# A change to a kernel

A Trainium2 kernel in raw Bass. Each change is traced through the code before it is run; then its result is given, and at the end why.

## The inputs

From the reference program:

~~~python
D_MODEL = 1024
BATCH = 1
SEQ = 1024
DEPTH = 1
GRID_W = 64
CTX_LEN = 256
D_MIX = 1024
D_FOURIER = 256
N_FOURIER_GROUPS = 4
FOURIER_GROUP = D_FOURIER // N_FOURIER_GROUPS
HEAD_DIM = 64
N_NA_HEADS = 12
D_NA = N_NA_HEADS * HEAD_DIM
NA_ROWS_MAX = 8
NA_COLS = 16
ROPE_THETA = 10000.0
N_GROUPS = 4
EXPERTS_PER_GROUP = 8
N_EXPERTS = N_GROUPS * EXPERTS_PER_GROUP
TOP_K = 2
D_EXPERT = 512
MOE_BLOCK = 128
N_MOD = 6
D_IN_PROJ = D_FOURIER + 3 * D_NA
EPS = 1e-6
kernel_name = "hymba_fnet_natten_hmoe_dit"
_drawn_inputs = setup_inputs
def setup_inputs(seed: int = 0) -> dict:
    key = jax.random.key(seed)
    ks = jax.random.split(key, 20)
    f32 = jnp.float32
    nrm = lambda k, shape, s: jax.random.normal(k, shape, f32) * s
    return {
        "x": nrm(ks[0], (BATCH, SEQ, D_MODEL), 1.0),
        "c": nrm(ks[1], (BATCH, D_MODEL), 1.0),
        "ctx": nrm(ks[2], (BATCH, CTX_LEN, D_MODEL), 1.0),
        "c_ctx": nrm(ks[3], (D_MODEL,), 1.0),
        "w_ada": nrm(ks[4], (DEPTH, D_MODEL, N_MOD * D_MODEL), 0.5 * D_MODEL ** -0.5),
        "b_ada": nrm(ks[5], (DEPTH, N_MOD * D_MODEL), 0.02),
        "g_norm1": 1.0 + nrm(ks[6], (DEPTH, D_MODEL), 0.05),
        "w_in": nrm(ks[7], (DEPTH, D_MODEL, D_IN_PROJ), D_MODEL ** -0.5),
        "w_fmix": nrm(ks[8], (DEPTH, D_FOURIER, D_FOURIER), D_FOURIER ** -0.5),
        "rpb": nrm(ks[9], (DEPTH, N_NA_HEADS, 2 * NA_ROWS_MAX - 1, 2 * NA_COLS - 1), 0.2),
        "g_out": 1.0 + nrm(ks[10], (DEPTH, D_MIX), 0.05),
        "w_out": nrm(ks[11], (DEPTH, D_MIX, D_MODEL), D_MIX ** -0.5),
        "g_norm2": 1.0 + nrm(ks[12], (DEPTH, D_MODEL), 0.05),
        "w_router_group": nrm(ks[13], (DEPTH, D_MODEL, N_GROUPS), D_MODEL ** -0.5),
        "w_router_expert": nrm(ks[14], (DEPTH, D_MODEL, N_EXPERTS), D_MODEL ** -0.5),
        "w_gate": nrm(ks[15], (DEPTH, N_EXPERTS, D_MODEL, D_EXPERT), D_MODEL ** -0.5),
        "w_up": nrm(ks[16], (DEPTH, N_EXPERTS, D_MODEL, D_EXPERT), D_MODEL ** -0.5),
        "w_down": nrm(ks[17], (DEPTH, N_EXPERTS, D_EXPERT, D_MODEL), D_EXPERT ** -0.5),
        "g_final": 1.0 + nrm(ks[18], (D_MODEL,), 0.05),
    }
def setup_inputs(seed=0):
    import zlib
    import numpy as np
    out = dict(_drawn_inputs(seed))
    spreads = {}
    factors = {'g_norm1': 3.441, 'rpb': 3.594, 'g_out': 3.268, 'g_norm2': 2.883}
    for name, (base, spread) in spreads.items():
        noise = np.random.default_rng([zlib.crc32(name.encode()), seed]).standard_normal(out[name].shape)
        drawn = base * np.exp(spread * noise) if base else spread * noise
        out[name] = __import__('jax').numpy.asarray(drawn.astype(out[name].dtype))
    for name, factor in factors.items():
        out[name] = (out[name] * factor).astype(out[name].dtype)
    return out
~~~

## The kernel

This version passes the check below. Parts that the changes do not touch are left out, as marked.

~~~python
from contextlib import ExitStack
import numpy as np
import concourse.bass as bass
from concourse import mybir
F32 = mybir.dt.float32
F32R = mybir.dt.float32r
BF16 = mybir.dt.bfloat16
I32 = mybir.dt.int32
ALU = mybir.AluOpType
ACT = mybir.ActivationFunctionType
AX = mybir.AxisListType
P = 128
D = 1024
KD = D // P
N = 1024
NT = N // P
# ... lines 17 to 19 left out
NH = 12
HP = NH // 2
# ... lines 22 to 43 left out
MIX_ORDER = [2, 3, 4, 5, 6, 7, 0, 1]
EARLY = 4
# ... lines 46 to 61 left out
class Arrays:
    def __init__(self, d):
        self.vecs, self.w_ada, self.x_nat, self.x_perm, self.ctx = d["vecs"], d["w_ada"], d["x_nat"], d["x_perm"], d["ctx"]
        self.w_chunks, self.w_fmix, self.w_out, self.w_router, self.bias = d["w_chunks"], d["w_fmix"], d["w_out"], d["w_router"], d["bias"]
        self.w_gate, self.w_up, self.w_down, self.g_final = d["w_gate"], d["w_up"], d["w_down"], d["g_final"]
        self.ident, self.chan, self.dft, self.rope, self.ropeq = d["ident"], d["chan"], d["dft"], d["rope"], d["ropeq"]
        self.before, self.route_c = d["before"], d["route_c"]
# ... lines 69 to 79 left out
def first_tiles(nc, m, a, s):
    with ExitStack() as stack:
# ... lines 82 to 95 left out
        with nc.Block(no_gpsimd_drain=True) as block:
# ... lines 97 to 242 left out
def project(nc, m, a, s):
    VC, QC0, FC = 3, 3, 3 + HP
    ITEMS = [10] * VC + [5] * HP + [4]
    FIRST = [sum(ITEMS[:c]) for c in range(len(ITEMS) + 1)]
    with ExitStack() as stack:
# ... lines 248 to 260 left out
        acc = [s.home[:, b * D:(b + 1) * D] for b in range(2)]
# ... lines 262 to 295 left out
        with nc.Block(no_gpsimd_drain=True) as block:
            @block.sync
            def _(sp):
# ... lines 299 to 334 left out
                for p in range(HP):
# ... lines 336 to 343 left out
                store_keys(HP - 1)
# ... lines 345 to 349 left out
                sp.wait_ge(plain_out, 16 * HP)
                for w in range(2):
                    sp.wait_ge(turned_out[w], 16 * HP)
                    sp.wait_ge(context_out[w], 16 * (HP // 2))
# ... lines 354 to 376 left out
            def _(act):
# ... lines 378 to 394 left out
                def split(q):
                    c = q // 2
                    wait_weights(act, s, c)
                    if q % 2 == 0 and c >= 2:
                        act.wait_ge(done, FIRST[c - 1])
                    if q % 2 == 1:
                        act.wait_ge(half_used, c)
                    act.activation(half_chunk(s, s.w_high2, q), raw_half(s, q), ACT.Copy).then_inc(s.half_high, 1)
# ... lines 403 to 475 left out
                for p in range(HP):
# ... lines 477 to 490 left out
                act.wait_ge(roped[1], HP)
# ... lines 492 to 496 left out
            def _(dve):
# ... lines 498 to 517 left out
                def split(q):
                    dve.wait_ge(s.half_high, q + 1)
                    dve.tensor_tensor(half_chunk(s, s.w_low2, q), raw_half(s, q), half_chunk(s, s.w_high2, q), ALU.subtract).then_inc(s.half_low, 1)
# ... lines 521 to 538 left out
                def modulation_out(j):
                    dve.wait_ge(modsum, j + 1)
                    if j == 2:
                        c.step(dve.tensor_tensor(tmp[:], p_m[:, 0:KD], s.vcol[:, 32:40], ALU.add))
                        dve.scalar_tensor_tensor(s.scale2[:], tmp[:], 1.0, s.vcol[:, 72:80], ALU.add, ALU.mult).then_inc(modmoved, 1)
                    else:
                        dst = {0: s.gate1, 1: s.shift2, 3: s.gate2}[j]
# ... lines 546 to 583 left out
                for p in range(HP):
# ... lines 585 to 598 left out
                rope_of(HP - 1, 1)
            @block.tensor
            def _(pe):
# ... lines 602 to 648 left out
                    if u >= 2:
                        pe.wait_ge(four_moved, u - 1)
                    dst = p_f[u % 2]
                    if u < AB:
                        for c in range(2):
                            last = pe.matmul(dst[:, c * DF:(c + 1) * DF], chan[:, c, :], fmix[:, u, :], start=True, stop=True)
                    elif u < G:
                        i = u - AB
                        pe.wait_ge(folded, 11)
                        rows = slice(i * P, (i + 1) * P)
                        for c in range(2):
                            pe.matmul(dst[:, 0:DF], plus[:, c, rows], ab[:, c, 0:DF], start=(c == 0), stop=(c == 1))
                        for c in range(2):
                            last = pe.matmul(dst[:, DF:], minus[:, c, rows], ab[:, c, DF:], start=(c == 0), stop=(c == 1 and i > 0))
                        if i == 0:
                            for c in range(2):
                                last = pe.matmul(dst[:, DF:], middle[:, c, :], ab[:, c, 0:DF], start=False, stop=(c == 1))
                    else:
                        i = u - G
                        pe.wait_ge(four_moved, G)
                        pe.wait_ge(dft_in[i % 2], 16 * (i // 2 + 1))
                        for n in range(NT // 2):
                            for c in range(2):
                                last = pe.matmul(dst[:, 0:DF], dft[i % 2][:, n, c, :], gg[:, n, c * DF:(c + 1) * DF],
                                                 start=(n + c == 0), stop=(n == NT // 2 - 1 and c == 1))
                    last.then_inc(four, 1)
                value(0, 0)
                value(0, 1)
                turn(1)
                turn(2)
                for g in range(1, 5):
                    value(0, 2 * g)
                    value(0, 2 * g + 1)
                    if g + 2 < 5:
                        turn(g + 2)
                for i in range(NT + 2):
                    value(1, i)
                modulation_sum(0)
                pe.wait_ge(fm_in, 32)
                for u in range(AB):
                    fourier(u)
                for i in range(NT + 2):
                    value(2, i)
                    if i == 5:
                        modulation_sum(1)
                for p in range(HP):
                    c = QC0 + p
                    for g in range(4):
                        channels(c, g, g // 2, slice((g % 2) * 512, (g % 2 + 1) * 512))
                        if g == 2 and p in (0, 2):
                            modulation_sum(2 + p // 2)
                    channels(c, 4, 1, slice(N, N + L))
                for i in range(4):
                    channels(FC, i, i // 2, slice((i % 2) * 512, (i % 2 + 1) * 512))
                for u in range(AB, G + NT):
                    fourier(u)
def attention(nc, m, a, s):
    TILES = tile_order()
    STEPS = HP * NT
    with ExitStack() as stack:
        t = Mem(nc, stack)
        head = lambda b, first, n: s.heads[b][:, first:first + n]
        qp, qr, kr = ([head(b, w * N, N) for b in range(2)] for w in range(3))
        kc = [head(b, 3 * N, L) for b in range(2)]
# ... lines 713 to 718 stand in the diff
        rsum = [t.sb(f"rsum{b}", [P, 2]) for b in range(2)]
        rinv, spread = [t.sb(f"rinv{b}", [P, 2]) for b in range(2)], [s.spread[:, b * P:(b + 1) * P] for b in range(2)]
        p_s = t.ps("p_s", [P, 3 * 512])
        p_t = t.ps("p_tr", [P, 3 * 512])
        p_o = [t.ps(f"p_o{b}", [P, 512]) for b in range(2)]
        v_in, tab_in, zeroed, c_in = s.v_in, [t.sem(f"tab_in{g}") for g in range(2)], t.sem("zeroed"), t.sem("c_in3")
        scored, biased, exped, inverted, turned, pt_act, pt_dve, weighted, normed, squared, summed = (t.sem(n) for n in (
            "scored", "biased", "exped", "inverted", "turned", "pt_act", "pt_dve", "weighted", "normed3", "squared3", "summed3"))
        def spots(n):
            half, j = TILES[n % NT]
# ... lines 729 to 735 stand in the diff
                    load_bias(sp, a, table[:, i, :], hp, i, tab_in[i // 4])
                sp.dma_start(s.vctx[:], a.v_rows[N:N + L, :].rearrange("(c p) n -> p c n", p=P)).then_inc(c_in, 16)
# ... lines 738 to 747 stand in the diff
                        sp.wait_ge(biased, 2 * max(n + 1, 3))
                        tables(hp + 1, i)
                    if i == 0 and 0 < hp and hp + 1 < HP:
                        load_pair(sp, a, s, hp + 1)
                    if i in (3, 5, 7) and hp + 1 < HP:
                        sp.wait_ge(weighted, n - 1)
                        load_values(sp, a, s, hp + 1, (i - 3) // 2)
# ... lines 755 to 760 stand in the diff
            @block.gpsimd
            def _(pool):
                pool.memset(table[:, :, LOC:LOC + L], 0.0).then_inc(zeroed, 1)
                pool.memset(s.acc, 0.0).then_inc(zeroed, 1)
                pool.wait_ge(zeroed, 2)
                def add_squares(hp, g):
                    u = 2 * hp + g
                    pool.wait_ge(squared, NT + u + 1)
                    if u >= 1:
                        pool.wait_ge(summed, u)
                    part = s.acc.rearrange("p (h n) -> p h n", h=2)[:, :, 2 * g * P:2 * (g + 1) * P]
                    pool.tensor_tensor(part, part, square.rearrange("p (h n) -> p h n", h=2), ALU.add).then_inc(summed, 1)
# ... lines 773 to 778 stand in the diff
                    act.wait_ge(turned, 2 * n + 1)
                    if n >= 2:
                        act.wait_ge(weighted, n - 1)
                    act.activation(probt[n % 2][:, 0:512], p_t[:, 0:512], ACT.Copy).then_inc(pt_act, 1)
                def square_pair(hp, g):
                    u = 2 * hp + g
                    part = nat_part(hp, g)
                    act.wait_ge(normed, 4 * (u + 1))
                    if u >= 1:
# ... lines 788 to 794 stand in the diff
                    act.wait_ge(squared, i)
                    act.activation(square[:, 0:DF], s.fout[:, i, :], ACT.Square, scale=DF ** -0.5, accum_out=s.ss[:, 0, i:i + 1]).then_inc(squared, 1)
                for n in range(STEPS + 2):
                    if 1 <= n <= STEPS:
                        move_turned(n - 1)
                    if n < STEPS:
                        for h in range(2):
                            act.wait_ge(biased, 2 * n + h + 1)
                            act.activation(prob[n % 2][:, h, :], prob[n % 2][:, h, :], ACT.Exp, bias=top[n % 2][:, h:h + 1], scale=-1.0,
                                           accum_out=rsum[n % 2][:, h:h + 1]).then_inc(exped, 1)
                    if n >= 6 and (n - 2) % 4 == 0:
                        u = (n - 2) // 4 - 1
                        square_pair(u // 2, u % 2)
                    if n in SPLIT_AT:
                        split(SPLIT_AT[n])
                square_pair(HP - 1, 1)
            @block.vector
            def _(dve):
                c = s.chain.on(dve)
                def bias(n):
                    hp, i = divmod(n, NT)
                    dve.wait_ge(scored, 2 * n + 2)
                    if n >= 2:
                        dve.wait_ge(turned, 2 * (n - 1))
                    for h in range(2):
                        if hp == 0 and i == 0 and h == 0:
                            dve.wait_ge(s.first_in, 64)
                        elif hp == 0 and i == 2 and h == 0:
                            dve.wait_ge(zeroed, 2)
                            dve.wait_ge(tab_in[0], 64)
                        elif i % 4 == 0 and h == 0:
                            dve.wait_ge(tab_in[i // 4], 128 * (hp + 1) - (64 if i == 0 else 0))
                        bias_tile = s.first_bias[i] if hp == 0 and i < 2 else table[:, i, :]
                        scores = p_s[:, P:P + KEYS] if h == 0 else p_s[:, P + KEYS:P + 2 * KEYS]
                        terms = bias_tile[:, 0:KEYS] if h == 0 else bias_tile[:, LOC:LOC + KEYS]
                        dve.tensor_tensor_reduce(prob[n % 2][:, h, :], scores, terms, -1.0, -LOWEST, ALU.add, ALU.min,
                                                 top[n % 2][:, h:h + 1]).then_inc(biased, 1)
                def move_turned(n):
                    dve.wait_ge(turned, 2 * n + 2)
                    if n >= 2:
                        dve.wait_ge(weighted, n - 1)
                        dve.wait_ge(normed, n - 1)
                    dve.tensor_copy(probt[n % 2][:, 512:2 * KEYS + P], p_t[:, 512:2 * KEYS + P]).then_inc(pt_dve, 1)
                def invert(n):
                    dve.wait_ge(exped, 2 * n + 2)
                    c.step(dve.reciprocal(rinv[n % 2][:], rsum[n % 2][:]))
                    dve.tensor_copy(spread[n % 2].rearrange("p (h d) -> p h d", h=2),
                                    rinv[n % 2][:].unsqueeze(2).to_broadcast([P, 2, HD])).then_inc(inverted, 1)
                def normalise(n):
                    hp, i, half, j = spots(n)
                    dve.wait_ge(weighted, n + 1)
                    dve.wait_ge(pt_dve, n + 1)
                    dve.tensor_tensor(s.nat[:, hp, i * P:(i + 1) * P], p_o[n % 2][:, 0:P], probt[n % 2][:, 2 * KEYS:2 * KEYS + P],
                                      ALU.mult).then_inc(normed, 1)
                def split(i):
                    k = MIX_ORDER[i]
                    dve.wait_ge(s.half_high, WO_FIRST + i + 1)
                    dve.scalar_tensor_tensor(s.wo_low[i][:], s.wo_raw[i], s.vcol[:, 80 + k:81 + k], s.wo_high[i][:],
                                             ALU.mult, ALU.subtract).then_inc(s.half_low, 1)
                for n in range(STEPS + 2):
                    if n < STEPS:
                        bias(n)
                    if 1 <= n <= STEPS:
                        move_turned(n - 1)
# ... lines 859 to 932 left out
def mix_and_route(nc, m, a, s):
    with ExitStack() as stack:
        t = Mem(nc, stack)
        home = lambda first, n: s.arena[:, first * 512:(first + n) * 512]
        gate1, scale2, shift2 = s.raw[1][:, 0:D], s.raw[1][:, D:2 * D], home(18, 2)
# ... lines 938 to 943 left out
        before, ones_b = t.sb("before", [P, P], BF16), t.sb("ones_b", [P, P], BF16)
# ... lines 945 to 977 left out
        with nc.Block(no_gpsimd_drain=True) as block:
            @block.sync
            def _(sp):
                def latents(i):
                    if i >= EARLY:
                        sp.wait_ge(s.half_low, WO_FIRST + i + 1)
                    sp.dma_start(s.x1[:, i, :], a.x_perm[i * P:(i + 1) * P, :]).then_inc(x_in[i % 2], 16)
                def row(j, dst):
                    sp.dma_start(dst, a.vec_rows[j:j + 1, :].to_broadcast([P, D])).then_inc(s.first_in, 16)
                latents(0)
                row(0, gate1)
                row(1, scale2)
                row(2, shift2)
# ... lines 991 to 1008 left out
            def _(pool):
# ... lines 1010 to 1014 left out
                c.step(pool.tensor_tensor(wrs[:], wr[:], s.scale2[:].unsqueeze(2).to_broadcast([P, KD, NG + NE]), ALU.mult))
# ... lines 1016 to 1018 left out
                                       digits[:, 2 * NT * d:2 * NT * (d + 1)].unsqueeze(2).to_broadcast([P, 2 * NT, NE]), ALU.mult).then_inc(coded, 1)
                pool.wait_ge(listed_ok, 2)
                for b in range(2):
                    pool.wait_ge(h_out[b], 16 * NT // 2)
                for n in range(2):
                    gather(pool, a, s, n)
                pool.wait_ge(coded, 2)
            @block.scalar
            def _(act):
                def nat_part(n, b):
                    return s.nat[:, 3 * b:3 * b + 3, n * P:(n + 1) * P]
                def high(n):
                    if n >= 2:
                        act.wait_ge(mixed, n - 1)
                    for b in range(2):
                        act.activation(nt_high[n % 2][:, 3 * b:3 * b + 3, :], nat_part(n, b), ACT.Copy).then_inc(split_high, 1)
                def high_f(n):
                    act.wait_ge(turned, run_f(n))
                    if n >= 2:
                        act.wait_ge(mixed, n - 1)
                    act.activation(nt_high[n % 2][:, HP:KD, :], p_r[:, 0:2 * P].rearrange("p (k q) -> p k q", k=2), ACT.Copy).then_inc(split_high, 1)
                def split(i):
                    k = MIX_ORDER[i]
                    act.wait_ge(s.wo_in, 16 * (KD + 3))
                    act.activation(s.wo_high[i][:], s.wo_raw[i], ACT.Copy, scale=s.vcol[:, 80 + k:81 + k]).then_inc(s.half_high, 1)
                def norm_x(n):
                    act.wait_ge(added, 2 * (n + 1))
                    act.wait_ge(rooted2, 2 * n)
                    act.activation(junk[:], s.x1[:, n, :], ACT.Square, accum_out=ss[:, 2, n:n + 1]).then_inc(rooted2, 1)
                    act.wait_ge(rooted2, 2 * n + 1)
                    act.activation(root[:, 2, n:n + 1], ss[:, 2, n:n + 1], ACT.Sqrt, scale=1.0 / D, bias=epsb[:, 0:1]).then_inc(rooted2, 1)
                def store_x(n):
                    act.wait_ge(scaled2, n + 1)
                    act.dma_start(a.h_rows[n * P:(n + 1) * P, :], xrow[n % 2][:]).then_inc(h_out[n % 2], 16)
                def move_x(n):
                    act.wait_ge(turned, run_x(n, 0))
                    if n >= 2:
                        act.wait_ge(logits, n)
                    act.activation(xt[n % 2][:, 0:4, :], p_t[0][:].rearrange("p (k q) -> p k q", k=4), ACT.Copy).then_inc(t_act, 1)
                high(0)
                for i in range(EARLY, KD):
                    split(i)
                act.wait_ge(pool_ok, 4)
                act.wait_ge(sums_ok, 2)
                act.activation(root[:, 0:2, :], ss[:, 0:2, :], ACT.Sqrt, bias=epsb[:, 0:1]).then_inc(rooted, 1)
                high_f(0)
                high(1)
                high_f(1)
                for n in range(NT):
                    norm_x(n)
                    if n + 2 < NT:
                        high(n + 2)
                    move_x(n)
                    if n + 2 < NT:
                        high_f(n + 2)
                    store_x(n)
                act.wait_ge(exps_in, 1)
                act.activation(gdif[:], gdif[:], ACT.Exp).then_inc(exps, 1)
                act.wait_ge(exps_in, 2)
                act.activation(wexp[:], wexp[:], ACT.Exp).then_inc(exps, 1)
                for b in range(2):
                    act.wait_ge(h_out[b], 16 * NT // 2)
            @block.vector
            def _(dve):
# ... lines 1083 to 1091 stand in the diff
                    step(tt(ratio[:], rstd[:, 1, :], ss[:, 1, :], ALU.mult))
                    step(tt(ratio[:], ratio[:], rstd[:, 0, :], ALU.mult))
                def scale_f(n):
                    ts(s.fout[:, n, :], s.fout[:, n, :], ratio[:, n:n + 1], None, ALU.mult).then_inc(scaled, 1)
                def low(n):
                    for b in range(2):
                        dve.wait_ge(split_high, 3 * n + b + 1)
                        tt(nt_low[n % 2][:, 3 * b:3 * b + 3, :], s.nat[:, 3 * b:3 * b + 3, n * P:(n + 1) * P],
                           nt_high[n % 2][:, 3 * b:3 * b + 3, :], ALU.subtract).then_inc(split_low, 1)
                def low_f(n):
                    dve.wait_ge(split_high, 3 * n + 3)
                    tt(nt_low[n % 2][:, HP:KD, :], p_r[:, 0:2 * P].rearrange("p (k q) -> p k q", k=2), nt_high[n % 2][:, HP:KD, :],
                       ALU.subtract).then_inc(split_low, 1)
                def split(i):
                    k = MIX_ORDER[i]
                    dve.wait_ge(s.half_high, WO_FIRST + i + 1)
                    stt(s.wo_low[i][:], s.wo_raw[i], s.vcol[:, 80 + k:81 + k], s.wo_high[i][:], ALU.mult, ALU.subtract).then_inc(s.half_low, 1)
                def residual(n):
                    dve.wait_ge(mixed, n + 1)
                    if n == 0:
                        dve.wait_ge(s.first_in, 112)
                    x1 = s.x1[:, n, :]
                    if n >= 1:
                        dve.wait_ge(added, 2 * n)
                    stt(gated.rearrange("p (c n) -> p c n", c=2), p_y[n % 2][:], rstd[:, 1, n:n + 1],
                        gate1.rearrange("p (c n) -> p c n", c=2), ALU.mult, ALU.mult).then_inc(added, 1)
                    dve.wait_ge(added, 2 * n + 1)
                    dve.wait_ge(x_in[n % 2], 16 * (n // 2 + 2))
                    tt(x1, x1, gated, ALU.add).then_inc(added, 1)
                def norm_x(n):
                    one = slice(n, n + 1)
                    dve.wait_ge(rooted2, 2 * (n + 1))
                    step(dve.reciprocal(rstd[:, 2, one], root[:, 2, one]))
                    newton(dve, c, rstd[:, 2, one], ss[:, 2, one], tmp[:, 2, one], D, n=1)
                    if n >= 2:
                        dve.wait_ge(h_out[n % 2], 16 * (n // 2))
                    if n == 0:
                        dve.wait_ge(s.first_in, 112)
                    x = xrow[n % 2]
                    step(stt(x[:], s.x1[:, n, :], rstd[:, 2, one], scale2, ALU.mult, ALU.mult))
                    tt(x[:], x[:], shift2, ALU.add).then_inc(scaled2, 1)
                def move_x(n):
                    dve.wait_ge(turned, run_x(n, 1))
                    if n >= 2:
                        dve.wait_ge(logits, n)
# ... lines 1137 to 1146 stand in the diff
                low(1)
                low_f(1)
                for n in range(NT):
# ... lines 1150 to 1157 stand in the diff
                dve.wait_ge(logits, NT + 1)
                step(tt(lg[:], p_l[:, 0:NT * (NG + NE)].rearrange("p (i n) -> p i n", i=NT),
                        rstd[:, 2, :].unsqueeze(2).to_broadcast([P, NT, NG + NE]), ALU.mult))
                step(tt(lg[:], lg[:], p_l[:, NT * (NG + NE):(NT + 1) * (NG + NE)].unsqueeze(1).to_broadcast([P, NT, NG + NE]), ALU.add))
                def bc(x, n):
                    return x.unsqueeze(2).to_broadcast([P, NT, n])
                def first_match(dst, values, top, d):
                    n = values.shape[2]
                    step(tt(key[:, :, 0:n], values, bc(top, n), ALU.is_equal))
                    step(tt(key[:, :, 0:n], key[:, :, 0:n], d, ALU.mult))
                    step(dve.tensor_reduce(kmax[:], key[:, :, 0:n], AX.X, ALU.max))
                    step(tt(dst, key[:, :, 0:n], bc(kmax[:], n), ALU.is_equal))
                lgg, lge = lg[:, :, 0:NG], lg[:, :, NG:NG + NE].rearrange("p i (g e) -> p i e g", g=NG)
                step(dve.tensor_reduce(gmax[:], lgg, AX.X, ALU.max))
                step(tt(gdif[:], lgg, bc(gmax[:], NG), ALU.subtract))
                dve.sem_inc(exps_in, 1)
                first_match(goh[:], lgg, gmax[:], desc[:, :, EPG - NG:EPG])
                step(tt(lpart[:], lge, goh[:].unsqueeze(2).to_broadcast([P, NT, EPG, NG]), ALU.mult))
                step(dve.tensor_reduce(lsel[:], lpart[:], AX.X, ALU.add))
                step(dve.tensor_reduce(lmax[:, 0, :], lsel[:], AX.X, ALU.max))
                first_match(eoh[:, 0], lsel[:], lmax[:, 0, :], desc)
                step(stt(lsel[:], eoh[:, 0], NEG, lsel[:], ALU.mult, ALU.add))
                step(dve.tensor_reduce(lmax[:, 1, :], lsel[:], AX.X, ALU.max))
                first_match(eoh[:, 1], lsel[:], lmax[:, 1, :], desc)
                halves = one_e.rearrange("p (k n) -> p k n", k=2)
                for k in range(2):
                    step(tt(halves[:, k].rearrange("p (i g e) -> p i g e", i=NT, g=NG), goh[:].unsqueeze(3).to_broadcast([P, NT, NG, EPG]),
                            eoh[:, k].unsqueeze(2).to_broadcast([P, NT, NG, EPG]), ALU.mult))
                tt(both[:, 0:NT, :].rearrange("p i e -> p (i e)"), halves[:, 0], halves[:, 1], ALU.add).then_inc(chosen, 1)
                step(tt(wexp[:], lmax[:, 1, :], lmax[:, 0, :], ALU.subtract))
                dve.sem_inc(exps_in, 1)
                dve.wait_ge(exps, 1)
                step(dve.tensor_reduce(gsum[:], gdif[:], AX.X, ALU.add))
                dve.wait_ge(ranked, 1)
                step(tt(pick.rearrange("p (k i) e -> p k (i e)", k=2), halves, p_r[:, 0:NT * NE].unsqueeze(1).to_broadcast([P, 2, NT * NE]), ALU.mult))
                step(dve.tensor_reduce(rk, pick, AX.X, ALU.add))
                for u in range(2 * NT):
                    ts(match[:, u, :], iota, rk[:, u:u + 1], None, ALU.is_equal).then_inc(matched, 1)
                dve.wait_ge(exps, 2)
                step(ts(den[:], wexp[:], 1.0, None, ALU.add))
                step(tt(den[:], den[:], gsum[:], ALU.mult))
                step(dve.reciprocal(s.gates[:, 0, :], den[:]))
                step(tt(s.gates[:, 1, :], s.gates[:, 0, :], wexp[:], ALU.mult))
                dve.wait_ge(listed, 1)
                list_rows(dve, c, p_t[0][:, 0:2 * NE], rowf[:], wrap[:], s.token[:], s.row[:])
                dve.sem_inc(listed_ok, 2)
                step(dve.tensor_copy(total, p_r[:, NT * NE:(NT + 1) * NE]))
            @block.tensor
            def _(pe):
                def turn_f(n):
                    pe.wait_ge(scaled, n + 1)
                    if n >= 1:
                        pe.wait_ge(split_low, 3 * n)
                    for k in range(2):
                        last = pe.transpose(p_r[:, k * P:(k + 1) * P], s.fout[:, n, k * P:(k + 1) * P], s.ident[:])
                    last.then_inc(turned, 1)
                def part(n, h, i):
                    w = slice(h * 512, (h + 1) * 512)
                    return products(pe, p_y[n % 2][:, h, :], nt_high[n % 2][:, i, :], nt_low[n % 2][:, i, :],
                                    s.wo_high[i][:, w], s.wo_low[i][:, w], start=(i == 0), stop=(i == KD - 1))
                def mix_na(n):
# ... lines 1219 to 1224 stand in the diff
                                if n == 0 and h == 0:
                                    pe.wait_ge(s.half_low, WO_FIRST + i + 1)
                                part(n, h, i)
                def mix_f(n):
                    pe.wait_ge(split_low, 3 * n + 3)
                    for h in range(2):
                        for i in range(HP, KD):
                            if n == 0 and h == 0:
                                pe.wait_ge(s.half_low, WO_FIRST + i + 1)
                            last = part(n, h, i)
                    last.then_inc(mixed, 1)
                def turn_x(n):
                    pe.wait_ge(added, 2 * (n + 1))
                    for b in range(2):
                        if n >= 1:
                            pe.wait_ge((t_act, t_dve)[b], n)
                        for k in range(4):
                            last = pe.transpose(p_t[b][:, k * P:(k + 1) * P], s.x1[:, n, (4 * b + k) * P:(4 * b + k + 1) * P], s.ident[:])
                        last.then_inc(turned, 1)
                def route(n):
                    pe.wait_ge(t_act, n + 1)
                    pe.wait_ge(t_dve, n + 1)
                    for k in range(KD):
                        last = pe.matmul(p_l[:, n * 36:(n + 1) * 36], xt[n % 2][:, k, :], wrs[:, k, :], start=(k == 0), stop=(k == KD - 1))
                    last.then_inc(logits, 1)
                def route_shift():
                    pe.wait_ge(pool_ok, 4)
                    for k in range(KD):
                        last = pe.matmul(p_l[:, NT * 36:(NT + 1) * 36], s.shift2[:, k:k + 1].to_broadcast([P, P]), wr[:, k, :],
                                         start=(k == 0), stop=(k == KD - 1))
                    last.then_inc(logits, 1)
                for n in range(NT):
                    last = pe.matmul(p_r[:, n:n + 1], s.acc[:, n * P:(n + 1) * P], s.ones[:, 0:1], start=True, stop=True)
# ... lines 1258 to 1268 stand in the diff
                        turn_f(1)
                        route_shift()
                    else:
                        route(n - 1)
                turn_x(NT - 1)
                route(NT - 1)
                pe.wait_ge(chosen, 1)
                flat = both[:].rearrange("p i e -> p (i e)")
                pe.matmul(p_r[:, 0:(NT + 1) * NE], before[:], flat, start=True, stop=False)
                for d in range(1, NT + 1):
                    last = pe.matmul(p_r[:, d * NE:(NT + 1) * NE], ones_b[:], flat[:, 0:(NT + 1 - d) * NE], start=False, stop=(d == NT))
                last.then_inc(ranked, 1)
                pe.wait_ge(coded, 2)
                for u in range(2 * NT):
                    pe.wait_ge(matched, u + 1)
                    last = pe.matmul(p_t[0][:, 0:2 * NE], match[:, u, :], code[:, u].rearrange("p d e -> p (d e)"), start=(u == 0), stop=(u == 2 * NT - 1))
                last.then_inc(listed, 1)
def keep_part(s, name):
    first, n = {"one_e": (0, 2 * NT * NE), "rk": (512, 2 * NT), "total": (528, NE), "work": (560, 464)}[name]
    return s.keep[:, first:first + n]
def gather(pool, a, s, n):
    pool.indirect_dma_start(s.xg[n % 2], None, a.h_rows, bass.IndirectOffsetOnAxis(ap=s.token[:, n:n + 1], axis=0),
                            bounds_check=N - 1, oob_is_err=False).then_inc(s.gathered[n % 2], 16)
def list_rows(dve, c, digits, rowf, wrap, token, row):
    n = token.shape[1]
    c.step(dve.tensor_copy(wrap, digits[:, n:2 * n]))
    c.step(dve.scalar_tensor_tensor(rowf, digits[:, 0:n], -float(P), wrap, ALU.mult, ALU.add))
    c.step(dve.tensor_scalar(wrap, rowf, -float(N), -float(N), ALU.is_ge, ALU.mult))
    c.step(dve.scalar_tensor_tensor(token, rowf, 2.0 * N, wrap, ALU.add, ALU.add))
    c.step(dve.tensor_scalar(row, rowf, 2.0 * N, None, ALU.add))
class ExpertTiles:
    def __init__(self, t, s):
        self.raw = s.raw + s.late_raw
        self.high = [t.sb(f"w_high{j}", [P, CHUNK], F32R) for j in range(SPLITS)]
        self.low = [t.sb(f"w_low{j}", [P, CHUNK], F32R) for j in range(SPLITS)]
        self.xg, self.y, self.silu, self.h = s.xg, s.y5, s.silu5, s.h5
        self.x_high, self.x_low = t.sb("x_high", [P, KD, CAP], F32R), t.sb("x_low", [P, KD, CAP], F32R)
        self.x_whole = s.keep.rearrange("p (k q) -> p k q", k=KD)
        self.h_whole = t.sb("h_whole", [P, KE, CAP])
        self.h_high, self.h_low = t.sb("h_high", [P, KE, CAP], F32R), t.sb("h_low", [P, KE, CAP], F32R)
        self.consts = t.sb("route_c5", [P, RC])
        self.over_token, self.over_row = t.sb("over_token", [P, OVB], I32), t.sb("over_row", [P, OVB], I32)
        self.tokens, self.rows = t.sb("tokens", [CAP, 1], I32), t.sb("rows", [CAP, 1], I32)
        self.p_x = t.ps("p_x", [P, KD, CAP])
        self.p_g, self.p_u = t.ps("p_g", [CAP, DE]), t.ps("p_u", [CAP, DE])
        self.p_h, self.p_y = t.ps("p_h", [P, KE, CAP]), t.ps("p_y5", [CAP, 2, 512])
        self.p_list = t.ps("p_list", [P, 512])
        self.over_work = t.sb("over_work", [P, D])
class OverTables:
    STEPS = 80
    def __init__(self, s, x):
        work, free = keep_part(s, "work"), x.over_work[:]
        self.one_e, self.rk, self.total = (keep_part(s, n) for n in ("one_e", "rk", "total"))
        self.iota, self.digits = x.consts[:, 64:64 + P], x.consts[:, 192:224]
        self.over, self.sums, self.first = work[:, 0:32], [work[:, 32:64], work[:, 64:96]], work[:, 96:128]
        self.start, self.turn, self.rest = work[:, 128:144], work[:, 144:160], work[:, 160:176]
        self.rowf, self.wrap = work[:, 176:192], work[:, 192:208]
        self.code = work[:, 208:464].bitcast(BF16).rearrange("p (u d b) -> p u d b", u=2 * NT, d=2)
        self.match = free.bitcast(BF16).rearrange("p (u q) -> p u q", u=2 * NT)
        self.wide = free
    def halve(self, c, tt, dst, x, n):
        while n > 2:
            n //= 2
# ... lines 1332 to 1403 left out
def chunk_order():
# ... lines 1405 to 1407 left out
    return order, {chunk: i for i, chunk in enumerate(order)}
# ... lines 1409 to 1419 left out
def main_experts(nc, t, a, s, x, q):
# ... lines 1421 to 1426 left out
    with nc.Block(no_gpsimd_drain=True) as block:
# ... lines 1428 to 1472 left out
            def split(n, j):
                i = place[n, j]
                act.wait_ge(loaded[j], 16 * (n + 1))
                if i >= SPLITS:
                    act.wait_ge(used, i - SPLITS + 1)
                act.activation(x.high[i % SPLITS][:], x.raw[j][:, :], ACT.Copy).then_inc(high_ok, 1)
# ... lines 1479 to 1524 left out
            def split(n, j):
                i = place[n, j]
                dve.wait_ge(high_ok, i + 1)
                dve.tensor_tensor(x.low[i % SPLITS][:], x.raw[j][:, :], x.high[i % SPLITS][:], ALU.subtract).then_inc(low_ok, 1)
# ... lines 1529 to 1625 left out
def spare_blocks(nc, t, a, s, x, q):
# ... lines 1627 to 1632 left out
    with nc.Block(no_gpsimd_drain=True) as block:
# ... lines 1634 to 1709 left out
def finish(nc, a, s):
    with ExitStack() as stack:
# ... lines 1712 to 1724 left out
        with nc.Block() as block:
# ... lines 1726 to 1756 left out
            def _(act):
# ... lines 1758 to 1760 left out
                for i in range(NT):
                    act.wait_ge(added, 2 * (i + 1))
                    act.activation(yy[i][:, 0, :], s.x1[:, i, :], ACT.Square, accum_out=ss[:, i:i + 1]).then_inc(rooted, 1)
                    for g, (t0, n) in enumerate(NORMS):
# ... lines 1765 to 1810 left out
def build(nc, arrays, out):
# ... lines 1812 to 1816 left out
    a.vec_rows = nc.dram_tensor("vec_rows", (3, D), F32).ap()
    a.qk_rows = nc.dram_tensor("qk_rows", (HP, P, 3 * N + L), F32).ap()
    with ExitStack() as stack:
# ... lines 1820 to 1825 left out
        s.scale2 = m.sb("scale2", [P, KD])
        s.shift2 = m.sb("shift2", [P, KD])
        s.gate1, s.gate2 = m.sb("gate1", [P, KD]), m.sb("gate2", [P, KD])
        s.ss = m.sb("ss4", [P, 3, NT])
        s.wo_in = m.sem("wo_in")
# ... lines 1831 to 1859 left out
        with ExitStack() as mixer:
            mm = Mem(nc, mixer)
            s.nat = s.arena[:, 0:HP * N].rearrange("p (k n) -> p k n", k=HP)
            s.wo_raw = [s.arena[:, (HP + i) * D:(HP + i + 1) * D] for i in range(EARLY)] + [s.x1[:, i, :] for i in range(EARLY, KD)]
            s.wo_high, s.wo_low = ([mm.sb(f"{n}{i}", [P, D], F32R) for i in range(EARLY)] for n in ("wo_high", "wo_low"))
            s.acc = mm.sb("acc", [P, N])[:]
# ... lines 1866 to 1870 left out
            for half, n in ((s.wo_high, "wo_high"), (s.wo_low, "wo_low")):
                half += [mm.sb(f"{n}{i}", [P, D], F32R) for i in range(EARLY, KD)]
# ... lines 1873 to 1882 left out
def weight_chunks(w_in):
    qk = w_in[:, DF:DF + 2 * DN].reshape(-1, 2 * NH, HD)[:, :, HEAD_ORDER].reshape(-1, 2, HP, P)
    values = [w_in[:, DF + 2 * DN + 256 * t:DF + 2 * DN + 256 * (t + 1)] for t in range(DN // 256)]
    pairs = [qk[:, :, p].reshape(-1, 2 * P) for p in range(HP)]
# ... lines 1887 to 1890 left out
def bias_tiles(rpb):
    out = np.empty((NH, NT, P, LOC), np.float32)
    for i, (h, j) in enumerate(tile_order()):
# ... lines 1894 to 1932 left out
def host_layout(x, c, ctx, c_ctx, w_ada, b_ada, g_norm1, w_in, w_fmix, rpb, g_out, w_out, g_norm2,
                w_router_group, w_router_expert, w_gate, w_up, w_down, g_final):
    h = {k: np.asarray(v) for k, v in dict(
        x=x, c=c, ctx=ctx, c_ctx=c_ctx, w_ada=w_ada, b_ada=b_ada, g_norm1=g_norm1, w_in=w_in, w_fmix=w_fmix, rpb=rpb,
        g_out=g_out, w_out=w_out, g_norm2=g_norm2, wrg=w_router_group, wre=w_router_expert, w_gate=w_gate,
# ... lines 1938 to 1943 left out
    for k in ("w_ada", "w_fmix", "w_out", "w_gate", "w_up", "w_down"):
# ... lines 1945 to 1960 left out
~~~

## The check

Each version is built for the chip and then run in the instruction-level simulator with its race detector on. The run must end, and the outputs must be finite and agree with the reference within bounds. A version can fail by a data race, a semaphore race, a deadlock, NaN or inf, wrong values, a read of memory that it has not written, or a refusal by the build. The simulator fills memory that was never written with NaN and refuses most reads of bytes that still belong to an earlier tile.

## Change 1, to the kernel above

~~~diff
--- before.py
+++ after.py
@@ -713,6 +713,7 @@
         square = s.raw[1][:, 0:512]
         vh, table = s.vh, s.low_home[:, 0:NT * N].rearrange("p (i n) -> p i n", i=NT)
         SPLIT_AT = {2 * NT + 6 * i: i for i in range(EARLY)}
+        STORE_AT = {2 * NT + 2: 0, 3 * NT + 2: 1, 4 * NT + 2: 2}
         prob = [t.sb(f"prob{b}", [P, 2, KEYS]) for b in range(2)]
         probt = [t.sb(f"probt{b}", [P, 2 * KEYS + P]) for b in range(2)]
         top = [t.sb(f"top{b}", [P, 2]) for b in range(2)]
@@ -729,7 +730,7 @@
             return n // NT, 4 * half + j, half, j
         def nat_part(hp, g):
             return s.nat[:, hp, :].rearrange("p (h n) -> p h n", h=2)[:, :, 2 * g * P:2 * (g + 1) * P]
-        with nc.Block() as block:
+        with nc.Block(no_gpsimd_drain=True) as block:
             @block.sync
             def _(sp):
                 def tables(hp, i):
@@ -738,10 +739,6 @@
                 for i in range(2, NT):
                     tables(0, i)
                 load_pair(sp, a, s, 1)
-                for j, x in enumerate((s.gate1, s.scale2, s.shift2)):
-                    sp.dma_start(a.vec_rows[j].rearrange("(k p) -> p k", p=P), x[:], allow_slow_non_contiguous=True).then_inc(s.wo_in, 16)
-                for i in range(EARLY):
-                    sp.dma_start(s.wo_raw[i], a.w_out[MIX_ORDER[i] * P:(MIX_ORDER[i] + 1) * P, :]).then_inc(s.wo_in, 16)
                 for n in range(STEPS):
                     hp, i = divmod(n, NT)
                     if hp + 1 < HP:
@@ -755,6 +752,13 @@
                     if i == 1 and 0 < hp:
                         sp.wait_ge(weighted, n - 1)
                         load_values(sp, a, s, hp, 3)
+                    if NT <= n < NT + EARLY:
+                        k = MIX_ORDER[n - NT]
+                        sp.dma_start(s.wo_raw[n - NT], a.w_out[k * P:(k + 1) * P, :]).then_inc(s.wo_in, 16)
+                    if n in STORE_AT:
+                        j = STORE_AT[n]
+                        sp.dma_start(a.vec_rows[j].rearrange("(k p) -> p k", p=P), (s.gate1, s.scale2, s.shift2)[j][:],
+                                     allow_slow_non_contiguous=True).then_inc(s.wo_in, 16)
                     if n == STEPS - NT + 2:
                         for k in range(EARLY, KD):
                             sp.dma_start(s.wo_raw[k], a.w_out[MIX_ORDER[k] * P:(MIX_ORDER[k] + 1) * P, :]).then_inc(s.wo_in, 16)
@@ -773,6 +777,7 @@
                 for hp in range(HP):
                     for g in range(2):
                         add_squares(hp, g)
+                pool.wait_ge(summed, 2 * HP)
             @block.scalar
             def _(act):
                 def move_turned(n):
@@ -788,7 +793,7 @@
                         act.wait_ge(summed, u)
                     act.activation(square.rearrange("p (h n) -> p h n", h=2), part, ACT.Square).then_inc(squared, 1)
                 def split(i):
-                    act.wait_ge(s.wo_in, 16 * (EARLY + 3))
+                    act.wait_ge(s.wo_in, 16 * EARLY)
                     k = MIX_ORDER[i]
                     act.activation(s.wo_high[i][:], s.wo_raw[i], ACT.Copy, scale=s.vcol[:, 80 + k:81 + k]).then_inc(s.half_high, 1)
                 for i in range(NT):
@@ -1083,9 +1088,10 @@
                 c = s.chain.on(dve)
                 step = c.step
                 tt, ts, stt = dve.tensor_tensor, dve.tensor_scalar, dve.scalar_tensor_tensor
-                def norm_groups():
+                def group_sums():
                     dve.wait_ge(sums_ok, 1)
                     ts(ss[:, 1, :], p_r[:, 0:NT], 1.0 / DN, None, ALU.mult).then_inc(sums_ok, 1)
+                def norm_groups():
                     dve.wait_ge(rooted, 1)
                     step(dve.reciprocal(rstd[:, 0:2, :], root[:, 0:2, :]))
                     newton(dve, c, rstd[:, 0:2, :], ss[:, 0:2, :], tmp[:, 0:2, :], 1, n=2)
@@ -1137,10 +1143,11 @@
                     dve.tensor_copy(xt[n % 2][:, 4:8, :], p_t[1][:].rearrange("p (k q) -> p k q", k=4)).then_inc(t_dve, 1)
                 low(0)
                 split(EARLY)
+                group_sums()
+                for i in range(EARLY + 1, KD):
+                    split(i)
                 norm_groups()
                 scale_f(0)
-                for i in range(EARLY + 1, KD):
-                    split(i)
                 low_f(0)
                 for n in range(1, NT):
                     scale_f(n)
@@ -1150,8 +1157,11 @@
                     residual(n)
                     if n + 2 < NT:
                         low(n + 2)
+                    if n < NT - 1:
+                        norm_x(n)
                     move_x(n)
-                    norm_x(n)
+                    if n == NT - 1:
+                        norm_x(n)
                     if n + 2 < NT:
                         low_f(n + 2)
                 dve.wait_ge(c_in, 48)
@@ -1219,6 +1229,8 @@
                     if n >= 2:
                         pe.wait_ge(added, 2 * (n - 2) + 1)
                     for i0, i1 in ((0, 3), (3, HP)):
+                        if n == 0 and i0 == 3:
+                            turn_f(0)
                         pe.wait_ge(split_low, 3 * n + i0 // 3 + 1)
                         for h in range(2):
                             for i in range(i0, i1):
@@ -1258,11 +1270,9 @@
                 last.then_inc(sums_ok, 1)
                 for n in range(NT):
                     mix_na(n)
-                    if n == 0:
-                        turn_f(0)
-                    else:
+                    if n >= 1:
                         turn_x(n - 1)
-                    if n + 1 < NT and n > 0:
+                    if 1 <= n < NT - 1:
                         turn_f(n + 1)
                     mix_f(n)
                     if n == 0:
~~~

### Trace

**Step 1. The hunks.**
- `STORE_AT = {18: 0, 26: 1, 34: 2}` is a new table.
- The attention block becomes `no_gpsimd_drain=True`.
- The three `vec_rows` stores and four `wo_raw` loads leave the prologue of SP. The loads go to n=8..11 and the stores to n=18, 26, 34. All raise `s.wo_in`.
- Pool gains `wait_ge(summed, 2 * HP)`.
- The wait in ACT `split` falls from 16*7=112 to 16*4=64.
- `norm_groups` is divided into `group_sums` and the rest. DVE `split(5..7)` moves between them.
- DVE `norm_x(n)` precedes `move_x(n)` for n<7.
- `turn_f(0)` moves inside `mix_na(0)`, before its i0=3 half.
- The `turn_f` guard is rewritten.

**Step 2. Pool drain and tail.** `add_squares` raises `summed` once for each u in 0..11, twelve in all, and 2*HP is 12. The wait is reachable. It also makes Pool see its last add finished before the block ends, which replaces the drain for the printed Pool work: two memsets, already awaited by `zeroed` 2, and these adds.

**Step 3. The early weight loads.** `wo_raw[0..3]` are loaded at SP steps 8..11 and first read by ACT at n=16. They lie in arena columns HP*D onward, past `s.nat`. They were legal to write before the loop, so a later write meets no new reader in the printed code. Each ACT `split(i)` waits for 64, which is four loads.

**Step 4. Can a store supply part of that 64?** Store 0 is issued at SP n=18, after `sp.wait_ge(biased, 38)`. The `bias(18)` wait is `turned` 34, which needs the turn of step 16 and so `Exp(16)`. On ACT, `Exp(16)` precedes `split(0)`, so this chain alone does not put the store after the wait. DVE `split(0)` waits for `s.half_high` at WO_FIRST+1, raised by ACT `split(0)`. If DVE runs it in iteration 16 or 17, `bias(18)` follows the ACT wait. The place of that call is in the lines left out. This stays undecided and is not counted as a fault. Once `split(0)` has passed on the four loads, later waits for 64 add nothing.

**Step 5. Total of `wo_in`.** Four loads, three stores and four late loads at n=42 make 11*16=176. The mix phase waits `16 * (KD + 3)` = 176 on ACT. The count agrees.

**Step 6. Who waits for the stores before `vec_rows` is read?** The removed 112 meant that all seven transfers, the stores among them, had landed before ACT could finish attention. With 64, only the loads are needed. Store 2 is issued at n=34 and nothing printed in attention waits for more than 64. The SP body ends with the late `wo_raw[k]` loads and has no wait on `wo_in`.

**Step 7. The reader.** In `mix_and_route`, SP does `latents(0)`, whose wait is skipped for i<EARLY, then `row(0, gate1)`, `row(1, scale2)`, `row(2, shift2)`. Each reads `a.vec_rows[j:j + 1, :]` by DMA. No wait lies between the start of the body and these reads.

Could the block boundary close it? The late loads are issued without a wait in attention, and their 176 is awaited only in mix, on ACT. `project` ends with explicit SP waits on its DRAM stores. The printed code thus relies on semaphores for DMA completion, and an engine reaching the end of its stream has only issued its transfers.

Could the common SP queue close it? The Trainium skill's DMA page says two DMAs through the same engine or queue are not ordered for a read after a write, and that the second must wait for the first's completion semaphore.

Could the mix wait for 176 close it? It stands on ACT in `split(4)`. SP's first dependence on that is `latents(4)` through `half_low`, called in lines left out after the `row` calls.

The store of row 2 and the read of row 2 in DRAM therefore have no wait on `wo_in` between them on SP. The same holds for rows 0 and 1.

**Step 8. `group_sums` and the splits.** PE raises `sums_ok` to 1 and DVE raises it to 2. ACT runs `split(4..7)`, then waits for 2. DVE waits for `half_high` from those splits, then for `rooted`. ACT does not need DVE's `split(5..7)`, so no cycle arises. The `p_r` read ends before `sums_ok` 2, and ACT's `rooted` follows it, so `ss` is ready for `norm_groups`.

**Step 9. `turn_f(0)` in `mix_na(0)`.** It waits for `scaled` 1. DVE reaches `scale_f(0)` after `low(0)`, the splits and `norm_groups`; none needs the first mix half. It writes `p_r` columns 0:256, while the open sums are in `p_y`, another tensor with one bank per h, so its cleared bits do not touch them. The order of increments on `turned` stays F0, F1, X0, F2, so the `run_f` and `run_x` order is kept. The guard `1 <= n < NT - 1` equals the old one.

**Step 10. `norm_x` before `move_x`.** For n=0, DVE waits for `rooted2` 2, which ACT gives after `added` 2 from `residual(0)`. For n=2 it waits for `h_out[0]` 16, from `store_x(0)`, which needs `scaled2` 1, already given. For n=6, `h_out[0]` 48 needs `store_x(4)`, whose `scaled2` 5 came in iteration 4. ACT does `norm_x(n)` before its own `move_x(n)`, so nothing waits in a ring. For n=7 the old order remains. `move_x` writes `xt` and `norm_x` writes `xrow`, `rstd`, `ss`, `tmp`: disjoint.

**Step 11. Weighing.** The reordering in mix closes. The `wo_in` question of step 4 depends on an unseen line. The missing `wo_in` wait between the moved `vec_rows` stores and the `row` reads stands on printed lines and does not depend on timing. The forecast is a data race in DRAM on `vec_rows`, reported when mix begins; the residual doubt is an unseen wait in attention's hidden tail or stricter block behaviour.

Verdict before the run: it fails with a data race (chance of passing: 27 in 100).

### Result

The version passed the check.

## Why change 1 passed

A near version failed with a data race:

~~~text
RaceCondition: Single-core race (core 0)
READ(acc) without proper synchronization with prior op WRITE(acc) which is Pool instruction #34, but this READ is only synchronized with Pool instructions through #33.
Prior Instruction I-3380 :  PL TensorTensor wait:S[summed3]>=11 out=[dt.float32@acc_set+256:[[1024, 128], [512, 2], [1, 256]]] in=[dt.float32@acc_set+256:[[1024, 128], [512, 2], [1, 256]], dt.float32@raw1_set:[[2048, 128], [1, 512]]] op=AluOpType.add  update:S[summed3]++1
[cut]
~~~

From that version to this one:

~~~diff
--- before.py
+++ after.py
@@ -778,4 +778,5 @@
                     for g in range(2):
                         add_squares(hp, g)
+                pool.wait_ge(summed, 2 * HP)
             @block.scalar
             def _(act):
~~~

The easiest break is at the end of attention. The change turns `nc.Block()` into `nc.Block(no_gpsimd_drain=True)`, so the boundary no longer drains Pool. The last `add_squares` (u = 11) writes `s.acc`, and `mix_and_route` reads it in `pe.matmul(p_r[:, n:n + 1], s.acc[:, n * P:(n + 1) * P], ...)`. The added `pool.wait_ge(summed, 2 * HP)` keeps this right. Twelve adds raise `summed` to 12, so Pool leaves the block only after its last add has completed.

The near version lacks only that line. Its message names a Pool TensorTensor with `wait:S[summed3]>=11` and output at `acc_set+256`, which is u = 11, g = 1. The READ is synchronized only through Pool #33, one short of #34. The reader is not named; it is likely the PE sum over `s.acc`. In the kernel before the change, the default drain of `nc.Block()` protected the pair.

The deciding rule comes from the message and code: without the drain, reaching the block's end does not cover Pool's last instruction, while a wait on its completion semaphore does. The GPSIMD page agrees that completion gates what waits on the semaphore. The pass settles nothing about the chip.

The trace in hindsight. Step 7 produced the wrong forecast. It took the missing `wo_in` wait between the `vec_rows` stores and `row(j, dst)` as a race that the check must report. The run reports none. The DMA page does say that sharing a queue does not order a read after a write. What the simulator counts as ordering there is not shown, and page and checker may differ. The move from the page's rule to a certain report was assumed.

Step 2 found the deciding line and the right count of 12, but named no reader of `s.acc`. The printed PE matmul into `p_r` was that reader. Following it would have shown this boundary as the riskiest one, closed by the wait. Step 11 did not weigh it at all.

Steps 5, 8, 9 and 10 recount correctly. Step 4 stayed undecided; the run reports no semaphore race there.

To carry over. When a block gives up its GpSimd drain, find the last Pool write, its reader in the next block, and a wait on that write's completion semaphore with the full count. A chip rule about DMA order on one queue does not by itself predict a report from the simulator: look first for a later DMA of that same queue, on the same SDMA engines, whose full count has been waited for, since by the DMA page its increments land after those engines' earlier writes.
